# A change to a kernel

A Trainium2 kernel in raw Bass. Each change is traced through the code before it is run; then its result is given, and at the end why.

## The inputs

From the reference program:

~~~python
D_MODEL = 1024
BATCH = 1
SEQ = 256
DEPTH = 2
HEAD_DIM = 64
N_HEAD_SLOTS = D_MODEL // HEAD_DIM
MIX_WIDTH = N_HEAD_SLOTS * HEAD_DIM
HEADS_PER_MIXER = N_HEAD_SLOTS // 2
KV_HEADS = 2
GROUP = HEADS_PER_MIXER // KV_HEADS
HQ = HEADS_PER_MIXER * HEAD_DIM
KVW = KV_HEADS * HEAD_DIM
Q_BLOCK = 128
NSA_CMP_LEN = 32
NSA_CMP_STRIDE = 16
NSA_SEL_LEN = 64
NSA_SEL_TOP = 8
NSA_WINDOW = 512
NSA_FORCE = 1e4
SWA_WINDOW = 128
MOBA_BLOCK = 256
MOBA_TOP = 3
MOBA_Q_CHUNK = 32
REL_BUCKETS = 32
REL_MAX_DIST = 128
D_FF = ((8 * D_MODEL // 3 + 255) // 256) * 256
RMS_EPS = 1e-6
NEG = -1e30
AB_WIDTH = HQ + 6 * KVW + 3 * HEADS_PER_MIXER + HQ + 2 * KVW
CD_WIDTH = HQ + 2 * KVW + 3 * HQ
N_EVEN = (DEPTH + 1) // 2
N_ODD = DEPTH // 2
DEPTH_2 = 1
MIX_WIDTH_2 = D_MODEL
ATTN_WIDTH = MIX_WIDTH_2 // 2
N_Q_HEADS = ATTN_WIDTH // HEAD_DIM
N_KV_HEADS = 2
KV_WIDTH = N_KV_HEADS * HEAD_DIM
TOK_WIDTH = MIX_WIDTH_2 - ATTN_WIDTH
N_TOK_HEADS = TOK_WIDTH // HEAD_DIM
CHUNK = 128
def setup_inputs(seed=0):
    out = dict(first_inputs(seed))
    for name, value in second_inputs(seed + 1).items():
        if name != "x":
            out[name + "_2"] = value
    return out
def setup_inputs(seed=0):
    import zlib
    import numpy as np
    out = dict(_drawn_inputs(seed))
    spreads = {}
    factors = {'swa_sinks': 8.0,
     'b_ada_2': 5.744,
     'g_norm1_2': 5.083,
     'g_q_2': 8.0,
     'g_k_2': 8.0,
     'g_tok_v_2': 8.0,
     'b_s_2': 8.0,
     'g_attn_out_2': 7.397,
     'g_tok_out_2': 7.247,
     'g_norm2_2': 5.274,
     'b_conv_2': 8.0}
    for name, (base, spread) in spreads.items():
        noise = np.random.default_rng([zlib.crc32(name.encode()), seed]).standard_normal(out[name].shape)
        drawn = base * np.exp(spread * noise) if base else spread * noise
        out[name] = __import__('jax').numpy.asarray(drawn.astype(out[name].dtype))
    for name, factor in factors.items():
        out[name] = (out[name] * factor).astype(out[name].dtype)
    return out
~~~

## The kernel

This version passes the check below. Parts that the changes do not touch are left out, as marked.

~~~python
import math
from contextlib import ExitStack
import numpy as np
import concourse.bass as bass
from concourse import mybir
F32 = mybir.dt.float32
F32R = mybir.dt.float32r
ALU = mybir.AluOpType
ACT = mybir.ActivationFunctionType
AX = mybir.AxisListType.X
P = 128
D = 1024
KT = D // P
S = 256
QT = S // P
HD = 64
H = 8
# ... lines 18 to 25 left out
COPIES = 16
# ... lines 27 to 31 left out
BASE = {}
# ... lines 33 to 35 left out
    BASE[_name] = _p
# ... lines 37 to 135 left out
def build_program(nc, A):
    with ExitStack() as ctx:
        def sb(name, shape, dt=F32):
# ... lines 139 to 149 left out
        proj = sb("proj", [P, 13, S])
        acc1 = proj[:, :, :].rearrange("p a b -> p (a b)")[:, 0:MW]
        early = proj[:, :, :].rearrange("p a b -> p (a b)")[:, 0:EARLY_COLS]
        vt = sb("vt", [P, QT, 5, P])
# ... lines 154 to 176 left out
        epst = sb("epst", [P, 1])
        nm = sb("nm", [P, 48, QT])
# ... lines 179 to 188 left out
        small = sb("small", [P, 64])
        bank = [ctx.enter_context(nc.psum_tensor(f"bank{i}", [P, 512], F32)) for i in range(8)]
# ... lines 191 to 193 left out
        def param(name, rows=P):
            at, n = PARAM[name]
            return par[0:rows, at:at + n]
# ... lines 197 to 222 left out
        strips_landed = sem("strips_landed")
# ... lines 224 to 235 left out
        proj_done = sem("proj_done")
        v_turned = sem("v_turned")
        v_ready = sem("v_ready")
# ... lines 239 to 243 left out
        scores_psum = sem("scores_psum")
        neg_ready = sem("neg_ready")
        prob_ready = sem("prob_ready")
        pt_psum = sem("pt_psum")
        pt_ready = sem("pt_ready")
# ... lines 249 to 279 left out
        qk_done = sem("qk_done")
        tokv_sq = sem("tokv_sq")
        tokv_ms = sem("tokv_ms")
        tokv_rstd = sem("tokv_rstd")
        tokv_ready = sem("tokv_ready")
# ... lines 285 to 299 left out
        PROJ0 = {"ab": 0, "cd": 16, "sb": 34}
        NPROJ = {"ab": 16, "cd": 18, "sb": 14}
        VALUES = {"ab": (range(13, 16), 0), "cd": (range(13, 18), 3), "sb": (range(5, 10), 8)}
        ATT = {"ab": [(0, 5, 2, 0, 0), (8, 5, 3, 1, 0), (16, 9, 4, 2, 8)], "cd": [(24, 0, 4, 0, 0)],
# ... lines 304 to 306 left out
        def mix_src(b):
            if b < 2:
                return sn[:, b, :]
            return proj[:, 5 + 2 * (b - 2):7 + 2 * (b - 2), :].rearrange("p a s -> p (a s)")
        def slot_of(a):
            return 0 if 24 <= a < 32 else a % 2
        def slot_freed(a):
# ... lines 314 to 320 stand in the diff
        qk_rs = (sn[:, 0, :], sn[:, 1, :], pt[:, 0, 0:S])
        qk_tiles = (proj[:, 0:2, :], proj[:, 2:4, :], proj[:, 4:5, :])
        TILE0 = {"f0": 0, "f1": FT, "f2": 2 * FT}
        def mod_jobs(m):
# ... lines 325 to 330 left out
        def jobs_done(phase, e):
            if phase == "ab":
                return JOBS_AT_START + min(KT, e + 1) if e < 100 else JOBS_END[0] + min(16, (e - 100) * 2 // 3)
            at = JOBS_END[2 if phase == "cd" else 4]
            n = NPROJ[phase]
            if phase == "cd":
                return at + min(10, (e * 5 + 5) // 8)
            return at + min(n // 2, (e + 1) // 2) if e < 100 else at + min(16, n // 2 + (e - 99))
        start_slots = ([modbuf[:, :, :].rearrange("p a b -> p (a b)")[:, n * D:(n + 1) * D] for n in range(3)]
                       + [otok[:, q, :] for q in range(QT)]
                       + [vt[:, :, :, :].rearrange("p q a b -> p (q a b)")[:, 0:D]])
# ... lines 342 to 357 left out
        def wait_y(eng, phase, b):
# ... lines 359 to 362 left out
            else:
                wait_unit(eng, BASE[phase] + 3 * FT - 1)
        def bcast(ap, shape):
            return ap.broadcast_to(shape)
# ... lines 367 to 374 left out
        def _(sp):
# ... lines 376 to 404 left out
            sp.dma_start(A["table"].rearrange("b h n -> h b n"),
                         pt[0:16, 1:2, :].broadcast_to((16, COPIES, 512))).then_inc(table_out, 16)
# ... lines 407 to 409 left out
            for g in range(G):
                sp.dma_start(cw[g * HD:(g + 1) * HD, g], A["cmp_w"][0]).then_inc(cw_landed, 16)
# ... lines 412 to 414 left out
            for e in range(24):
# ... lines 416 to 420 left out
                if e == 4:
                    sp.wait_ge(misc_psum, misc["cmpk"] + 1)
                    for g in range(G):
                        sp.dma_start(cw[g * HD:(g + 1) * HD, g], A["cmp_w"][1]).then_inc(cw_landed, 16)
                if e == 9:
                    sp.wait_ge(misc_psum, misc["cmpv"] + 1)
                    sp.wait_ge(table_out, 16)
                    for a in range(P // COPIES):
                        diag = bass.AP(A["table"].tensor, P - 1 - COPIES * a,
                                       [[16 * 512 - 1, COPIES], [512, 16], [1, S]])
                        sp.dma_start(strips[COPIES * a:COPIES * (a + 1), :, :],
                                     diag).then_inc(strips_landed, 16)
# ... lines 433 to 477 left out
        def _(pool):
# ... lines 479 to 485 left out
            nc.gpsimd.memset(epst[:, :], EPS).then_inc(eps_ready, 1)
# ... lines 487 to 497 left out
            f0, cd, f1, sb0, f2 = (BASE[f] // 3 for f in ("f0", "cd", "f1", "sb", "f2"))
# ... lines 499 to 501 left out
            wait_y(pool, "ab", 3)
# ... lines 503 to 509 left out
            wait_y(pool, "cd", 3)
# ... lines 511 to 522 left out
        def _(act):
            chain = Count(act_done)
            def link(ins):
                chain.inc(ins)
                act.wait_ge(chain.sem, chain.now())
# ... lines 528 to 545 left out
            def norm_rstd(n):
                act.wait_ge(sq_used, 4 * n + 4)
                link(nc.scalar.activation(lnms[:, :], bank[6][:, 0:S], ACT.Ln, bias=epst[:, 0:1], scale=1.0 / D))
                nc.scalar.activation(rstd[:, :], lnms[:, :], ACT.Exp, scale=-0.5).then_inc(rstd_ready, 1)
# ... lines 550 to 555 left out
            def norm_a(a, split_first=False):
# ... lines 557 to 562 left out
                if a < 6:
                    for b in range(4):
# ... lines 565 to 567 left out
                        for k in range(2 * b, 2 * b + 2):
                            last = nc.scalar.activation(hH[:, k, :], tt[:, k, :], ACT.Identity,
                                                        bias=mv[:, a, k:k + 1])
# ... lines 571 to 575 left out
            def take_proj(phase, e, dst, scale=1.0, func=ACT.Copy):
                wait_unit(act, BASE[phase] + e)
                nc.scalar.activation(dst, proj_bank(phase, e)[:, 0:S], func, scale=scale).then_inc(proj_done, 1)
# ... lines 579 to 584 left out
            def exp_rows(a, buf, src_banks=None):
                act.wait_ge(neg_ready, a + 1)
                if src_banks is None:
                    cuts = ((0, P), (P, 3 * P))
                else:
                    cuts = ((0, S), (S, 2 * S))
                for q, (lo, up) in enumerate(cuts):
                    src = sn[:, buf, lo:up] if src_banks is None else src_banks[:, lo:up]
                    last = nc.scalar.activation(pr[:, buf, lo:up], src, ACT.Exp, bias=nm[:, a, q:q + 1],
                                                scale=-1.0, accum_out=sm[:, a, q:q + 1])
                last.then_inc(prob_ready, 1)
# ... lines 596 to 600 left out
            def ffn(phase, norm):
                base = BASE[phase]
                g0 = TILE0[phase]
                def step(t, i=None):
# ... lines 605 to 611 left out
                    act.wait_ge(unit_used[1], at((base + 3 * t + 1) // 3 + 1, 2))
# ... lines 613 to 615 left out
                    else:
                        row = conv[:, t] if i is None else conv[:, bass.ds(i * 2 + t, 1)].rearrange("p o c -> p (o c)")
                        for n in range(2):
                            last = nc.scalar.activation(pr[:, t % 2, n * S:(n + 1) * S], bk[:, n * S:(n + 1) * S],
                                                        ACT.Identity, bias=row[:, 4 * n + 3:4 * n + 4],
                                                        scale=row[:, 4 * n + 1:4 * n + 2])
# ... lines 622 to 627 left out
                    if t >= 2:
                        act.wait_ge(unit_used[2], at((base + 3 * (t - 2) + 2) // 3 + 1, 2))
# ... lines 630 to 637 left out
                hi.at = base + 3 * FT + 3
                nc.scalar.preload_act_table_set("natural_log_exp_and_others")
# ... lines 640 to 643 left out
            nc.scalar.preload_act_table_set("natural_log_exp_and_others")
            nc.scalar.activation(gwH[:, :, :].rearrange("p k n -> p (k n)"), param("wga"), ACT.Copy).then_inc(gw_ready, 1)
# ... lines 646 to 648 left out
            for e in range(16):
                split_upto(min(e + 5, 27))
                if e == 12:
                    act.wait_ge(cmp_sub, 1)
                    nc.scalar.activation(pr[:, 0, 0:S], sn[:, 0, 0:S], ACT.Exp, scale=-1.0).then_inc(cmp_exp, 1)
# ... lines 654 to 659 stand in the diff
                else:
                    take_value("ab", e)
                if e == 13:
# ... lines 663 to 671 stand in the diff
            oT_high(0)
            for e in range(16, 24):
                split_upto(min(e + 5, 27))
            norm_b(0, "ab")
# ... lines 676 to 679 left out
            base = BASE["cd"]
            end = base + CD_UNITS
            for e in range(18):
                split_upto(min(base + e + 5, end + 3))
                if e == 17:
                    act.wait_ge(pt_psum, 24)
                    exp_rows(24, 0)
                if e < 13:
                    scale = -0.125 if e < 4 else (0.125 if 5 <= e < 9 else 1.0)
                    take_proj("cd", e, proj[:, e, :], scale)
                else:
                    take_value("cd", e)
            for h in range(H + 1):
                if 1 <= h < H:
                    act.wait_ge(pt_psum, 24 + h)
                    exp_rows(24 + h, 0)
                if h < H:
                    act.wait_ge(zabs_ready, h + 1)
                    link(nc.scalar.activation(stick_sp[h % 2], stick_sp[h % 2], ACT.Exp, scale=-1.0))
                    nc.scalar.activation(stick_sp[h % 2], stick_sp[h % 2], ACT.Ln,
                                         bias=ones[:, 0:1]).then_inc(zlog_ready, 1)
                if h >= 1:
                    act.wait_ge(fw_ready, h)
                    nc.scalar.activation(stick_w[(h - 1) % 2], stick_w[(h - 1) % 2], ACT.Exp).then_inc(w_ready, 1)
            oT_high(4)
            for e in range(18, 27):
                split_upto(min(base + e + 5, end + 3))
            norm_b(2, "cd")
# ... lines 708 to 711 left out
            base = BASE["sb"]
            end = base + SB_UNITS
            for e in range(14):
                split_upto(min(base + e + 5, end + 3))
                if e < 5:
                    take_proj("sb", e, proj[:, e, :])
                    act.wait_ge(proj_done, PROJ0["sb"] + e + 1)
                    nc.scalar.activation(tt[:, e, :], proj[:, e, :], ACT.Square).then_inc(qk_sq, 1)
                elif e == 5:
                    take_value("sb", e)
                    act.wait_ge(qk_ms, 5)
                    for n, src in enumerate((bank[2][:, :], bank[3][:, :], bank[6][:, 0:S])):
                        dst = qk_rs[n]
                        link(nc.scalar.activation(dst, src, ACT.Ln, bias=epst[:, 0:1], scale=1.0 / HD))
                        nc.scalar.activation(dst, dst, ACT.Exp, scale=-0.5).then_inc(qk_rstd, 1)
# ... lines 727 to 739 stand in the diff
            act.wait_ge(tokms, 1)
            link(nc.scalar.activation(lnms[:, :], bank[2][:, 0:S], ACT.Ln, bias=epst[:, 0:1], scale=1.0 / 512))
            nc.scalar.activation(rstd[:, :], lnms[:, :], ACT.Exp, scale=-0.5).then_inc(tokrstd, 1)
            def mix_high(n):
# ... lines 744 to 749 left out
            for q in range(QT):
                link(nc.scalar.activation(sn[:, q, :], otok[:, q, 0:512], ACT.Square,
                                          accum_out=small[:, 48 + q:49 + q]))
            link(nc.scalar.activation(small[:, 50:52], small[:, 48:50], ACT.Ln, bias=epst[:, 0:1], scale=1.0 / 512))
            nc.scalar.activation(small[:, 52:54], small[:, 50:52], ACT.Exp, scale=-0.5).then_inc(an_in, 1)
            mix_high(2)
            mix_high(3)
            for e in range(14, 24):
                split_upto(min(base + e + 5, end + 3))
# ... lines 759 to 762 left out
        def _(dve):
            chain = Count(dve_done)
            def link(ins):
                chain.inc(ins)
                dve.wait_ge(chain.sem, chain.now())
# ... lines 768 to 783 left out
            def job(q):
# ... lines 785 to 791 left out
                if k == 0:
                    V.tensor_scalar(dst, src, cc[:, 0:1], None, ALU.mult).then_inc(mod_used, 1)
                else:
                    V.scalar_tensor_tensor(out=dst, in0=src, scalar=cc[:, k:k + 1], in1=dst,
                                           op0=ALU.mult, op1=ALU.add).then_inc(mod_used, 1)
# ... lines 797 to 817 left out
            def norm_a(a):
                n = NORMS.index(f"A{a}")
                scale = sc1[:, a, :] if a < 6 else normw[:, 10, :]
# ... lines 821 to 859 left out
            def values(phase, e):
                tiles, first = VALUES[phase]
                if e - 1 in tiles:
                    col = e - 1 - tiles[0]
                    n = first + col
                    dve.wait_ge(v_turned, n + 1)
                    V.tensor_copy(vt[:, :, col, :], bank[n % 2][:, 0:S].rearrange("p (q n) -> p q n", q=QT)
                                  ).then_inc(v_ready, 1)
            def neg_scores(a, strip, first=3e38):
                dve.wait_ge(scores_psum, a + 1)
                if a >= 2:
                    dve.wait_ge(prob_ready, slot_freed(a))
                bk = bank[4 + slot_of(a)]
                V.tensor_tensor_reduce(sn[:, slot_of(a), 0:P], bk[:, 0:P], strips[:, strip, P:S], 1.0, first,
                                       ALU.add, ALU.min, nm[:, a, 0:1])
                V.tensor_tensor_reduce(sn[:, slot_of(a), P:3 * P], bk[:, P:3 * P], strips[:, strip, :], 1.0, first,
                                       ALU.add, ALU.min, nm[:, a, 1:2]).then_inc(neg_ready, 1)
            def take_pt(a, width=384):
                dve.wait_ge(pt_psum, a + 1)
# ... lines 879 to 886 left out
            def take_o(j, a0, col, add, signal=None):
                dve.wait_ge(pv_done, a0 + H)
                for q in range(QT):
# ... lines 890 to 892 left out
                    if add:
                        tmp = sq[:, q, :].rearrange("p (h d) -> p h d", d=HD)
                        link(V.tensor_tensor(tmp, src, f, ALU.mult))
                        ins = V.tensor_tensor(dst, dst, tmp, ALU.add)
                    else:
                        ins = V.tensor_tensor(dst, src, f, ALU.mult)
# ... lines 899 to 907 left out
            def ffn(phase, m):
                base = BASE[phase]
                g0 = TILE0[phase]
                def step(t, i=None, jobs=False):
# ... lines 912 to 919 left out
                    if phase == "f2":
                        row = conv[:, t] if i is None else conv[:, bass.ds(i * 2 + t, 1)].rearrange("p o c -> p (o c)")
                        dve.wait_ge(zc_ready, at(t + 1, 2))
                        for n in range(2):
# ... lines 924 to 928 left out
                            ins = V.scalar_tensor_tensor(out=dst[:, 0:S - 1], in0=z[:, 1:S],
# ... lines 930 to 934 left out
                    V.tensor_tensor(sn[:, t % 2, S:2 * S], sn[:, t % 2, 0:S], up, ALU.mult).then_inc(af_ready, 1)
# ... lines 936 to 938 left out
                    if jobs:
# ... lines 940 to 945 left out
                        V.scalar_tensor_tensor(out=half, in0=modbuf[:, q % 2, :], scalar=cc[:, bass.ds(i, 1)],
                                               in1=half, op0=ALU.mult, op1=ALU.add).then_inc(mod_used, 1)
# ... lines 948 to 982 left out
            def compressed_input(e, n):
                dve.wait_ge(proj_done, e + 1)
                base_ap = proj[:, e, :]
                win = bass.AP(base_ap.tensor, base_ap.offset, [list(base_ap.ap[0]), [1, CLEN], [CSTR, NCMP]])
                V.tensor_tensor(sn[:, n, :].rearrange("p (l n) -> p l n", n=16)[:, :, 0:NCMP], win,
                                bcast(param("pe").unsqueeze(2), [P, CLEN, NCMP]), ALU.add).then_inc(kpe_ready, 1)
            for e in range(16):
# ... lines 990 to 1003 left out
                if e == 10:
                    take("vrep")
                    vcb = pt[:, 0, :].rearrange("p (h d) -> p h d", d=HD)
                    for g in range(G):
                        rep = bcast(bank[7][:, g * HD:(g + 1) * HD].unsqueeze(1), [P, H // G, HD])
                        hm = bcast(const("headmask")[:, g * 4:(g + 1) * 4].unsqueeze(2), [P, H // G, HD])
                        ins = V.tensor_tensor(vcb[:, g * 4:(g + 1) * 4, :], rep, hm, ALU.mult)
                    taken(ins)
                    mod_vector(0, "mod0g", 16, 24)
                if e == 11:
                    take("cscore")
                    s3 = sn[:, 0, 0:S].rearrange("p (r n) -> p r n", n=16)
                    for q in range(QT):
                        for g in range(G):
                            heads = slice(g * (H // G), (g + 1) * (H // G))
                            s4 = sn[:, 0, q * P:(q + 1) * P].rearrange("p (h n) -> p h n", n=16)[:, heads]
                            scores_ = bank[7 - g][:, q * HD:(q + 1) * HD].rearrange("p (h n) -> p h n", n=16)
                            ins = V.tensor_tensor(s4, scores_, bc[:, q, :, heads].rearrange("p n h -> p h n"), ALU.add)
                            taken(ins) if q == QT - 1 and g == G - 1 else link(ins)
                    dve.wait_ge(misc_taken, misc["cscore"] + 1)
                    link(V.tensor_reduce(cm[:, 0, :], s3, AX, ALU.min))
                    V.tensor_tensor(s3, s3, bcast(cm[:, 0, :].unsqueeze(2), [P, 16, 16]),
# ... lines 1026 to 1031 left out
                if e == 13:
                    dve.wait_ge(cmp_exp, 1)
                    p3 = pr[:, 0, 0:S].rearrange("p (r n) -> p r n", n=16)
                    link(V.tensor_reduce(cm[:, 1, :], p3, AX, ALU.add))
                    link(V.reciprocal(cm[:, 2, :], cm[:, 1, :]))
                    link(V.tensor_tensor(rg[:, :, :], cm[:, 2, :].rearrange("p (q h) -> p h q", q=QT),
                                         bcast(const("rowvalid").unsqueeze(1), [P, H, QT]), ALU.mult))
                    for q in range(QT):
                        take(f"cpt{q}")
                        taken(V.tensor_copy(sn[:, 1, q * P:(q + 1) * P], bank[7][:, 0:P]))
                if e == 14:
                    dve.wait_ge(gate_exp, 1)
                    link(V.tensor_scalar(small[:, 0:48], small[:, 0:48], 1.0, None, ALU.add))
# ... lines 1045 to 1053 stand in the diff
                    taken(V.tensor_tensor(otok[:, q, 0:512].rearrange("p (h d) -> p h d", d=HD),
                                          bank[7][:, :].rearrange("p (h d) -> p h d", d=HD),
# ... lines 1056 to 1067 stand in the diff
                if 1 <= s <= 24:
                    take_pt(s - 1)
                jobs_upto(jobs_done("ab", 100 + s))
                if s >= 10 and (s - 10) % 8 == 0 and s < 28:
                    j = (s - 10) // 8
# ... lines 1073 to 1076 left out
            dve.wait_ge(neg_ready, 24)
            V.tensor_tensor(sinkx[:, :, :], nm[:, 16:24, :], bcast(param("sinks").unsqueeze(2), [P, H, QT]),
                            ALU.add).then_inc(sink_in, 1)
            dve.wait_ge(sink_exp, 1)
            dve.wait_ge(prob_ready, 24)
            link(V.tensor_tensor(sm[:, 16:24, :], sm[:, 16:24, :], sinkx[:, :, :], ALU.add))
# ... lines 1083 to 1088 left out
            norm_a(1)
            ffn("f0", 2)
            norm_b(1, 1)
            norm_a(2)
            base = BASE["cd"]
# ... lines 1094 to 1100 stand in the diff
            mask = const("stickmask")
            def stick_in(h):
                dve.wait_ge(z_psum, h + 1)
                if h >= 2:
                    dve.wait_ge(fw_ready, h - 1)
                link(V.tensor_tensor(stick_z_buf[h % 2], bank[5][:, 0:384], mask, ALU.add))
                if h >= 2:
                    dve.wait_ge(suf_psum, h - 1)
                V.scalar_tensor_tensor(out=stick_sp[h % 2], in0=stick_z_buf[h % 2], scalar=-1.0,
                                       in1=stick_z_buf[h % 2], op0=ALU.mult, op1=ALU.max).then_inc(zabs_ready, 1)
            values("cd", 18)
            for s in range(H + 1):
                if 1 <= s < H:
                    neg_scores(24 + s, s)
                if s < H:
# ... lines 1116 to 1124 left out
                if s < H:
# ... lines 1126 to 1128 left out
            dve.wait_ge(prob_ready, 32)
            row_factor(24, None)
            take_o(0, 24, 0, False)
            dve.wait_ge(stick_pv, H)
# ... lines 1133 to 1135 left out
            for e in range(18, 27):
                split_upto(min(base + e + 5, end + 3))
                jobs_upto(min(lo.job + 1, JOBS_END[3]))
            norm_b(2, 2)
            norm_a(3)
            ffn("f1", 4)
            norm_b(3, 3)
# ... lines 1143 to 1148 stand in the diff
                values("sb", e)
                if e == 7:
                    for n, tiles in enumerate(qk_tiles):
                        flat = tiles.rearrange("p a s -> p (a s)")
                        dve.wait_ge(qk_rstd, n + 1)
                        V.scalar_tensor_tensor(out=flat, in0=flat,
                                               scalar=qgain[:, 0:1] if n < 2 else param("gqk")[:, 1:2],
                                               in1=qk_rs[n], op0=ALU.mult, op1=ALU.mult).then_inc(qk_n, 1)
                if e == 9:
                    for n, tiles in enumerate(qk_tiles):
                        w = 2 if n < 2 else 1
                        cos, sin = (bcast(const(c).unsqueeze(1), [P, w, S]) for c in ("cos", "sin"))
# ... lines 1161 to 1163 left out
                        link(V.tensor_tensor(rot, src, sin, ALU.mult))
                        link(V.tensor_tensor(tiles, tiles, cos, ALU.mult))
                        V.tensor_tensor(tiles, tiles, rot, ALU.add).then_inc(qk_done, 1)
                if e == 11:
                    dve.wait_ge(v_ready, 13)
                    for q in range(QT):
                        v2 = vt[:, q, 1:5, :].rearrange("p a b -> p (a b)")
# ... lines 1171 to 1185 stand in the diff
                if t == 0:
                    dve.wait_ge(proj_done, PROJ0["sb"] + 14)
                bs = bcast(param("bs")[:, t * P:(t + 1) * P].unsqueeze(1), [P, QT, P])
                dst = sn[:, t % 2, 0:S]
                link(V.tensor_tensor(dst.rearrange("p (c n) -> p c n", c=QT),
                                     bank[2 + t % 2][:, 0:S].rearrange("p (c n) -> p c n", c=QT), bs, ALU.add))
# ... lines 1192 to 1205 stand in the diff
            gout = param("gout")
            dve.wait_ge(tokrstd, 1)
            for b in range(2):
                for k in range(2):
                    t = 2 * b + k
                    last = V.scalar_tensor_tensor(out=proj[:, 5 + t, :], in0=proj[:, 5 + t, :],
                                                  scalar=gout[:, 4 + t:5 + t], in1=rstd[:, :],
                                                  op0=ALU.mult, op1=ALU.mult)
# ... lines 1214 to 1219 left out
            dve.wait_ge(prob_ready, 40)
# ... lines 1221 to 1225 left out
            for q in range(QT):
                V.tensor_scalar(otok[:, q, 0:512], otok[:, q, 0:512], small[:, 52 + q:53 + q], None,
                                ALU.mult).then_inc(an_out, 1)
            for b in range(2):
                dve.wait_ge(oT_psum, 8 + b + 1)
                for k in range(2):
                    last = V.tensor_scalar(sn[:, b, k * S:(k + 1) * S], bank[4 + b][:, k * S:(k + 1) * S],
                                           gout[:, 2 * b + k:2 * b + k + 1], None, ALU.mult)
# ... lines 1234 to 1236 left out
            for e in range(14, 24):
                split_upto(min(base + e + 5, end + 3))
# ... lines 1239 to 1245 left out
        def _(pe):
            mm = nc.tensor.matmul
# ... lines 1248 to 1257 left out
            def sum_squares(n, fill=None):
                if n >= 1:
                    pe.wait_ge(rstd_ready, n)
                for b in range(4):
# ... lines 1262 to 1264 left out
                    mm(bank[6][:, 0:S], ones, sq[:, b % 2, 0:S], start=(b == 0), stop=(b == 3),
                       skip_group_check=True).then_inc(sq_used, 1)
            def mod_columns(cols, acc):
                for j in cols:
                    last = mm(bank[7][:, j:j + P], acc[:, j * P:(j + 1) * P], ones, start=True, stop=True,
                              skip_group_check=True)
# ... lines 1271 to 1274 left out
            def project(phase, e, first_h=None):
                p = BASE[phase] + e
                if e >= 2:
                    pe.wait_ge(proj_done, PROJ0[phase] + e - 1)
                unit_ready(p)
                slot = p % RING
                H3 = wH[:, slot, :].rearrange("p (k n) -> p k n", k=KT)
                L3 = wL[:, slot, :].rearrange("p (k n) -> p k n", k=KT)
                out = proj_bank(phase, e)[:, 0:S]
                for k in range(KT):
                    if first_h is not None and k % 2 == 0:
                        pe.wait_ge(h_ready, first_h + k // 2 + 1)
                    last = three(out, H3[:, k], L3[:, k], hH[:, k], hL[:, k], k == 0, k == KT - 1)
                last.then_inc(unit_used[p % 3], 1)
            def turn_values(phase, e):
                tiles, first = VALUES[phase]
                if e - 1 in tiles:
                    n = first + e - 1 - tiles[0]
                    pe.wait_ge(proj_done, PROJ0[phase] + e)
                    if n - first >= 2:
                        pe.wait_ge(v_ready, n - 1)
                    for q in range(QT):
                        last = nc.tensor.transpose(bank[n % 2][:, q * P:(q + 1) * P],
                                                   sq[:, n % 2, q * P:(q + 1) * P], ident)
                    last.then_inc(v_turned, 1)
# ... lines 1300 to 1314 left out
            def transposes(a, cuts):
                pe.wait_ge(prob_ready, a + 1)
# ... lines 1317 to 1321 left out
                last.then_inc(pt_psum, 1)
            def pv(a, h, j, vcol):
# ... lines 1324 to 1330 left out
                mm(o[1], w[:, 2 * P:3 * P], v[1], start=False, stop=True, skip_group_check=True).then_inc(pv_done, 1)
# ... lines 1332 to 1354 left out
            def ffn(phase, a):
                base = BASE[phase]
# ... lines 1357 to 1405 left out
            def scores(a, h, qtile, ktile):
                r = slice((h // 4) * HD, (h // 4 + 1) * HD)
                q, k = proj[r, qtile + h % 4, :], proj[r, ktile, :]
                bk = bank[4 + slot_of(a)]
                mm(bk[:, 0:P], q[:, 0:P], k[:, 0:P], start=True, stop=True, skip_group_check=True)
                mm(bk[:, P:3 * P], q[:, P:2 * P], k, start=True, stop=True,
                   skip_group_check=True).then_inc(scores_psum, 1)
            pe.wait_ge(small_landed, 32)
            pe.wait_ge(early_landed, 16)
            mm(bank[7][0:16, :], param("reltab", REL), early_const("onehot_rel", REL), start=True,
# ... lines 1416 to 1418 left out
            for q in range(QT):
                for g in range(4):
                    last = mm(bank[7][:, q * P + g * 32:q * P + (g + 1) * 32], hot[:, g, q * P:(q + 1) * P],
                              param("relblock"), start=True, stop=True, skip_group_check=True)
# ... lines 1423 to 1429 left out
            def compress(name, n):
                pe.wait_ge(cw_landed, 32 * (n + 1))
                pe.wait_ge(kpe_ready, n + 1)
                misc_free(name)
                win = sn[:, n, :].rearrange("p (l n) -> p l n", n=16)
                for l in range(CLEN):
                    last = mm(bank[7][0:NCMP, 0:P], win[:, l, 0:NCMP], cw[:, :, l, :], start=(l == 0),
# ... lines 1437 to 1445 stand in the diff
                    compress("cmpk", 0)
                if e == 7:
                    compress("cmpv", 1)
                if e == 5:
# ... lines 1450 to 1452 left out
                if e == 9:
                    misc_free("vrep")
                    mm(bank[7][:, 0:P], const("select", NCMP), vcs[0:NCMP, :], start=True,
# ... lines 1456 to 1458 left out
                if e == 10:
                    misc_free("cscore")
                    pe.wait_ge(proj_done, 9)
                    for g in range(G):
                        mm(bank[7 - g][:, 0:P], ident, const("stickmask")[:, P:S],
                           start=True, stop=False, skip_group_check=True)
                        r = slice(g * HD, (g + 1) * HD)
                        for q in range(QT):
                            for h in range(H // G):
                                c0 = (q * (H // G) + h) * 16
                                last = mm(bank[7 - g][:, c0:c0 + NCMP], proj[r, 5 + h, q * P:(q + 1) * P],
                                          kc[r, 0:NCMP], start=False, stop=True, skip_group_check=True)
# ... lines 1471 to 1478 left out
                if e == 12:
# ... lines 1480 to 1482 left out
                                                   const("ident", 24)[:, 0:24])
                    last.then_inc(misc_psum, 1)
                    for q in range(QT):
                        misc_free(f"cpt{q}")
# ... lines 1487 to 1497 stand in the diff
            turn_values("ab", 16)
            def attention(phase):
                atts = ATT[phase]
                a0 = atts[0][0]
                n = 8 * len(atts)
                for s in range(n + 2):
                    if s < n:
                        j, h = s // 8, s % 8
                        if s == 0:
                            pe.wait_ge(proj_done, PROJ0[phase] + NPROJ[phase])
                        if s >= 2:
                            pe.wait_ge(neg_ready, a0 + s - 1)
# ... lines 1510 to 1523 stand in the diff
            attention("ab")
            turn_otok(0, 1)
            for m in range(KT):
                y_unit("ab", m, 16 + m)
            norm_sums("B0")
            norm_sums_with("A1", 1, acc0)
# ... lines 1530 to 1542 stand in the diff
                bk = bank[5]
                if h >= 1:
                    pe.wait_ge(zabs_ready, h)
# ... lines 1546 to 1551 stand in the diff
                    pe.wait_ge(fw_ready, h)
                bk, w = bank[7], stick_sp[h % 2]
                mm(bk[:, S:3 * P], const("tri"), w[:, S:3 * P], start=True, stop=True, skip_group_check=True)
                mm(bk[:, 0:S], const("tri"), w[:, 0:S], start=True, stop=False, skip_group_check=True)
                mm(bk[:, P:S], const("neg1"), w[:, S:3 * P], start=False, stop=True,
                   skip_group_check=True).then_inc(suf_psum, 1)
            def stick_out(h):
                pe.wait_ge(w_ready, h + 1)
                v = [vt[:, kt, 1 + h // 2, (h % 2) * HD:(h % 2 + 1) * HD] for kt in range(QT)]
                o = [bank[2 + q][:, h * HD:(h + 1) * HD] for q in range(QT)]
                w = stick_w[h % 2]
# ... lines 1563 to 1570 stand in the diff
                    pe.wait_ge(neg_ready, 24 + s)
                    scores(24 + s, s, 0, 4)
                    stick_z(s)
                if 1 <= s <= H:
                    if s == 1:
# ... lines 1576 to 1578 left out
                if s == 2:
                    pe.wait_ge(v_ready, VALUES["cd"][1] + 5)
# ... lines 1581 to 1583 left out
            turn_otok(4, 2)
            for m in range(KT):
                y_unit("cd", m, base + 18 + m, (unit_used[2],) if m == 7 else ())
            norm_sums("B2")
            norm_sums_with("A3", 3, acc0)
# ... lines 1589 to 1596 stand in the diff
                    pe.wait_ge(qk_sq, e)
                    out = bank[(2, 2, 3, 3, 6)[e - 1]][:, ((e - 1) % 2) * S:((e - 1) % 2 + 1) * S]
                    mm(out, const("blockones"), tt[:, e - 1, :], start=True, stop=True,
                       skip_group_check=True).then_inc(qk_ms, 1)
                if e == 8:
                    for n, tiles in enumerate(qk_tiles):
                        w = 2 if n < 2 else 1
                        pe.wait_ge(qk_n, n + 1)
                        mm(bank[(2, 3, 6)[n]][:, 0:w * S], const("rot"), tiles.rearrange("p a s -> p (a s)"),
                           start=True, stop=True).then_inc(qk_rot, 1)
            turn_values("sb", 14)
            def token_mix(t):
# ... lines 1609 to 1614 stand in the diff
                    h = 2 * t + n
                    for c in range(QT):
                        last = mm(bank[2 + t % 2][n * HD:(n + 1) * HD, c * P:(c + 1) * P],
                                  vt[:, c, 1 + t, n * HD:(n + 1) * HD], wst[:, h, :], start=True, stop=True,
                                  skip_group_check=True)
# ... lines 1620 to 1637 stand in the diff
                    token_mix(s - 1)
                if s == 6:
                    pe.wait_ge(tok_ready, 4)
                    for t in range(4):
                        last = mm(bank[2][:, 0:S], ones, sq[:, t // 2, (t % 2) * S:(t % 2 + 1) * S], start=(t == 0),
                                  stop=(t == 3))
                    last.then_inc(tokms, 1)
                if s >= 2:
                    h = s - 2
                    a = a0 + h
                    pe.wait_ge(pt_ready, a + 1)
                    g = h // 4
                    for q in range(QT):
                        for kt in range(QT):
                            last = mm(bank[q][:, h * HD:(h + 1) * HD], pt[:, a % 2, (2 * q + kt) * P:(2 * q + kt + 1) * P],
                                      vt[:, kt, 0, g * HD:(g + 1) * HD], start=(kt == 0), stop=(kt == 1),
                                      skip_group_check=True)
# ... lines 1655 to 1663 left out
            for m in range(KT):
                y_unit("sb", m, base + 14 + m, (unit_used[1], unit_used[2]) if m == 7 else ())
# ... lines 1666 to 1732 left out
    put("gtokv", np.tile(a["g_tok_v_2"], (P, 1)))
# ... lines 1734 to 1767 left out
~~~

## The check

Each version is built for the chip and then run in the instruction-level simulator with its race detector on. The run must end, and the outputs must be finite and agree with the reference within bounds. A version can fail by a data race, a semaphore race, a deadlock, NaN or inf, wrong values, a read of memory that it has not written, or a refusal by the build. The simulator fills memory that was never written with NaN and refuses most reads of bytes that still belong to an earlier tile.

## Change 1, to the kernel above

~~~diff
--- before.py
+++ after.py
@@ -314,7 +314,7 @@
             return a if 24 <= a < 32 else a - 1
         def proj_bank(phase, e):
             last = NPROJ[phase] - e
-            return bank[4 + e % 2] if last > 2 or phase == "sb" else bank[4 - last]
+            return bank[4 + e % 2] if last > 2 else bank[4 - last]
         stick_z_buf = [sq[:, n, 0:384] for n in range(2)]
         stick_sp = [otok[:, n, 512:896] for n in range(2)]
         stick_w = [pr[:, 1, 0:384], sn[:, 1, 0:384]]
@@ -654,6 +654,7 @@
                 if e == 15:
                     act.wait_ge(misc_psum, misc["cpt1"] + 1)
                     exp_rows(0, 0)
+                    exp_rows(1, 1)
                 if e < 13:
                     scale = -0.125 if e >= 5 else 1.0
                     take_proj("ab", e, proj[:, e, :], scale)
@@ -663,9 +664,8 @@
                     act.wait_ge(misc_taken, misc["gatesT"] + 1)
                     nc.scalar.activation(small[:, 0:48], gt[:, :, :].rearrange("p q n -> p (q n)"), ACT.Exp,
                                          scale=-1.0).then_inc(gate_exp, 1)
-            for a in range(1, 24):
-                if a >= 2:
-                    act.wait_ge(pt_psum, a - 1)
+            for a in range(2, 24):
+                act.wait_ge(pt_psum, a - 1)
                 exp_rows(a, a % 2)
             act.wait_ge(sink_in, 1)
             nc.scalar.activation(sinkx[:, :, :], sinkx[:, :, :], ACT.Exp).then_inc(sink_exp, 1)
@@ -727,13 +727,18 @@
                 elif e < 10:
                     take_value("sb", e, func=ACT.Gelu_apprx_tanh)
                 else:
+                    if e == 13:
+                        nc.scalar.preload_act_table_set("natural_log_exp_and_others")
+                        act.wait_ge(tokv_ms, 1)
+                        link(nc.scalar.activation(small[:, 16:32], small[:, 0:16], ACT.Ln, bias=epst[:, 0:1],
+                                                  scale=1.0 / HD))
+                        nc.scalar.activation(small[:, 32:48], small[:, 16:32], ACT.Exp, scale=-0.5
+                                             ).then_inc(tokv_rstd, 1)
+                        exp_rows(32, 0, bank[4])
+                        exp_rows(33, 1, bank[5])
                     take_proj("sb", e, proj[:, e - 5, :], func=ACT.Gelu_apprx_tanh)
             nc.scalar.preload_act_table_set("natural_log_exp_and_others")
-            exp_rows(32, 0, bank[4])
-            act.wait_ge(tokv_ms, 1)
-            link(nc.scalar.activation(small[:, 16:32], small[:, 0:16], ACT.Ln, bias=epst[:, 0:1], scale=1.0 / HD))
-            nc.scalar.activation(small[:, 32:48], small[:, 16:32], ACT.Exp, scale=-0.5).then_inc(tokv_rstd, 1)
-            for a in range(33, 40):
+            for a in range(34, 40):
                 if a >= 34:
                     act.wait_ge(pt_psum, a - 1)
                 exp_rows(a, a % 2, bank[4 + a % 2])
@@ -1045,9 +1050,6 @@
                     link(V.reciprocal(gt[:, :, :].rearrange("p q n -> p (q n)"), small[:, 0:48]))
                     link(V.tensor_tensor(rg[:, :, :], rg[:, :, :],
                                          gt[:, :, :].rearrange("p q (h j) -> p j h q", j=3)[:, 0], ALU.mult))
-                if e == 15:
-                    dve.wait_ge(strips_landed, 16 * (P // COPIES))
-                    neg_scores(0, 0)
                 if e >= 14:
                     q = e - 14
                     take(f"cpv{q}")
@@ -1056,12 +1058,16 @@
                                           bcast(rg[:, :, q:q + 1], [P, H, HD]), ALU.mult))
                 if e == 15:
                     dve.wait_ge(misc_taken, misc["cpv1"] + 1)
+                if e == 14:
+                    dve.wait_ge(strips_landed, 16 * (P // COPIES))
+                if e >= 14:
+                    neg_scores(e - 14, e - 14)
                 values("ab", e)
                 jobs_upto(jobs_done("ab", e))
             for s in range(24 + 4):
                 if s == 2:
                     values("ab", 16)
-                if 1 <= s < 24:
+                if 2 <= s < 24:
                     j = s // 8
                     strip = s % 8 + (8 if j == 2 else 0)
                     neg_scores(s, strip, nsink[:, s % 8:s % 8 + 1] if j == 2 else 3e38)
@@ -1094,7 +1100,7 @@
             end = base + CD_UNITS
             for e in range(18):
                 split_upto(min(base + e + 5, end + 3))
-                if e == 17:
+                if e == 16:
                     neg_scores(24, 0)
                 values("cd", e)
                 jobs_upto(jobs_done("cd", e))
@@ -1143,6 +1149,18 @@
             norm_a(4)
             base = BASE["sb"]
             end = base + SB_UNITS
+            def token_values():
+                dve.wait_ge(tokv_rstd, 1)
+                for q in range(QT):
+                    v3 = vt[:, q, 1:5, :].rearrange("p a b -> p (a b)").rearrange("p (h d) -> p h d", d=HD)
+                    link(V.tensor_tensor(v3, v3, bcast(small[:, 32 + 8 * q:40 + 8 * q].unsqueeze(2), [P, H, HD]),
+                                         ALU.mult))
+                    V.tensor_tensor(v3, v3, bcast(param("gtokv").unsqueeze(1), [P, H, HD]),
+                                    ALU.mult).then_inc(tokv_ready, 1)
+            def block_min(a):
+                dve.wait_ge(scores_psum, a + 1)
+                V.tensor_reduce(nm[:, a, :], bank[4 + a % 2][:, :].rearrange("p (q n) -> p q n", q=QT), AX,
+                                ALU.min).then_inc(neg_ready, 1)
             link(V.tensor_scalar(qgain[:, 0:1], param("gqk")[:, 0:1], -0.125, None, ALU.mult))
             for e in range(14):
                 split_upto(min(base + e + 5, end + 3))
@@ -1171,15 +1189,11 @@
                         link(V.tensor_tensor(sn[:, q, :], v2, v2, ALU.mult))
                     V.tensor_reduce(small[:, 0:16], sn[:, :, :].rearrange("p q (h d) -> p (q h) d", d=HD), AX,
                                     ALU.add).then_inc(tokv_ms, 1)
+                if e >= 12:
+                    block_min(20 + e)
+                if e == 13:
+                    token_values()
                 jobs_upto(jobs_done("sb", e))
-            def token_values():
-                dve.wait_ge(tokv_rstd, 1)
-                for q in range(QT):
-                    v3 = vt[:, q, 1:5, :].rearrange("p a b -> p (a b)").rearrange("p (h d) -> p h d", d=HD)
-                    link(V.tensor_tensor(v3, v3, bcast(small[:, 32 + 8 * q:40 + 8 * q].unsqueeze(2), [P, H, HD]),
-                                         ALU.mult))
-                    V.tensor_tensor(v3, v3, bcast(param("gtokv").unsqueeze(1), [P, H, HD]),
-                                    ALU.mult).then_inc(tokv_ready, 1)
             def token_mixed(t):
                 dve.wait_ge(tok_psum, t + 1)
                 u = proj[:, 5 + t, :]
@@ -1192,14 +1206,10 @@
                 link(V.tensor_tensor(u, dst, u, ALU.mult))
                 V.tensor_tensor(sq[:, t // 2, (t % 2) * S:(t % 2 + 1) * S], u, u, ALU.mult).then_inc(tok_ready, 1)
             for a in range(32, 40 + 1):
-                if a < 40:
-                    dve.wait_ge(scores_psum, a + 1)
-                    V.tensor_reduce(nm[:, a, :], bank[4 + a % 2][:, :].rearrange("p (q n) -> p q n", q=QT), AX,
-                                    ALU.min).then_inc(neg_ready, 1)
+                if 34 <= a < 40:
+                    block_min(a)
                 if a >= 33:
                     take_pt(a - 1, 512)
-                if a == 32:
-                    token_values()
                 if 33 <= a <= 36:
                     token_mixed(a - 33)
                 jobs_upto(jobs_done("sb", 99 + max(0, min(a, 38) - 33)))
@@ -1437,9 +1447,9 @@
                               stop=(l == CLEN - 1))
                 last.then_inc(misc_psum, 1)
             for e in range(16):
-                if e == 15:
-                    pe.wait_ge(proj_done, PROJ0["ab"] + 13)
-                    scores(0, 0, ATT["ab"][0][1], ATT["ab"][0][2])
+                if e >= 14:
+                    pe.wait_ge(proj_done, PROJ0["ab"] + e - 1)
+                    scores(e - 14, e - 14, ATT["ab"][0][1], ATT["ab"][0][2])
                 project("ab", e, 0 if e == 0 else None)
                 turn_values("ab", e)
                 if e == 3:
@@ -1487,11 +1497,8 @@
                         pe.wait_ge(cmp_exp, 1)
                         nc.tensor.transpose(bank[7][:, 0:P], pr[:, 0, q * P:(q + 1) * P],
                                             ident).then_inc(misc_psum, 1)
-                if e >= 14:
-                    q = e - 14
-                    if e == 15:
-                        pe.wait_ge(proj_done, PROJ0["ab"] + 14)
-                        scores(1, 1, ATT["ab"][0][1], ATT["ab"][0][2])
+                if e in (13, 14):
+                    q = e - 13
                     misc_free(f"cpv{q}")
                     mm(bank[7][:, :], sn[:, 1, q * P:(q + 1) * P], pt[:, 0, :], start=True,
                        stop=True).then_inc(misc_psum, 1)
@@ -1510,14 +1517,14 @@
                         if s >= 2:
                             scores(a0 + s, h, atts[j][1], atts[j][2])
                     if 1 <= s <= n:
-                        if s == 2 and phase == "ab":
+                        if s == 2:
                             pe.wait_ge(misc_taken, misc["cpv1"] + 1)
                         transposes(a0 + s - 1, 3)
-                    if s == 2:
-                        pe.wait_ge(v_ready, VALUES[phase][1] + len(VALUES[phase][0]))
                     if s >= 2:
                         a = s - 2
                         j, h = a // 8, a % 8
+                        if h == 0:
+                            pe.wait_ge(v_ready, VALUES[phase][1] + j + 1)
                         if j == 2 and h == 0:
                             pe.wait_ge(o_taken, 1)
                         pv(a0 + a, h, j, atts[j][3])
@@ -1530,13 +1537,6 @@
             ffn("f0", 1)
             norm_sums("B1")
             norm_sums_with("A2", 2, acc1)
-            base = BASE["cd"]
-            for e in range(18):
-                if e == 17:
-                    pe.wait_ge(proj_done, PROJ0["cd"] + 15)
-                    scores(24, 0, 0, 4)
-                project("cd", e, 8 if e == 0 else None)
-                turn_values("cd", e)
             def stick_z(h):
                 r = slice((h % 2) * HD, (h % 2 + 1) * HD)
                 q, k = proj[r, 5 + h // 2, :], proj[r, 9 + h // 2, :]
@@ -1546,6 +1546,16 @@
                 mm(bk[:, 0:S], k[:, 0:P], q, start=True, stop=True, skip_group_check=True)
                 mm(bk[:, S:3 * P], k[:, P:S], q[:, P:S], start=True, stop=True,
                    skip_group_check=True).then_inc(z_psum, 1)
+            base = BASE["cd"]
+            for e in range(18):
+                if e == 16:
+                    pe.wait_ge(proj_done, PROJ0["cd"] + 15)
+                    scores(24, 0, 0, 4)
+                if e == 17:
+                    pe.wait_ge(proj_done, PROJ0["cd"] + 16)
+                    stick_z(0)
+                project("cd", e, 8 if e == 0 else None)
+                turn_values("cd", e)
             def stick_suffix(h):
                 pe.wait_ge(sp_ready, h + 1)
                 if h >= 1:
@@ -1563,8 +1573,6 @@
                 mm(o[0], w[:, 0:P], v[0], start=True, stop=True, skip_group_check=True)
                 mm(o[1], w[:, P:S], v[0], start=True, stop=False, skip_group_check=True)
                 mm(o[1], w[:, S:3 * P], v[1], start=False, stop=True, skip_group_check=True).then_inc(stick_pv, 1)
-            pe.wait_ge(proj_done, PROJ0["cd"] + 16)
-            stick_z(0)
             turn_values("cd", 18)
             for s in range(H + 2):
                 if 1 <= s < H:
@@ -1589,8 +1597,20 @@
             ffn("f1", 3)
             norm_sums("B3")
             norm_sums_with("A4", 4, acc1)
+            def block_scores(h):
+                a = 32 + h
+                r = slice((h // 4) * HD, (h // 4 + 1) * HD)
+                q, k = proj[r, h % 4, :], proj[r, 4, :]
+                mm(bank[4 + a % 2][:, 0:S], q[:, 0:P], k, start=True, stop=True, skip_group_check=True)
+                mm(bank[4 + a % 2][:, S:2 * S], q[:, P:S], k, start=True, stop=True,
+                   skip_group_check=True).then_inc(scores_psum, 1)
             base = BASE["sb"]
             for e in range(14):
+                if e >= 12:
+                    if e == 12:
+                        pe.wait_ge(qk_done, 3)
+                    pe.wait_ge(proj_done, PROJ0["sb"] + e - 1)
+                    block_scores(e - 12)
                 project("sb", e, 16 if e == 0 else None)
                 turn_values("sb", e)
                 if 1 <= e <= 5:
@@ -1609,6 +1629,7 @@
                 if t == 0:
                     pe.wait_ge(wst_landed, 16)
                     pe.wait_ge(tokv_ready, 2)
+                    pe.wait_ge(proj_done, PROJ0["sb"] + 14)
                 if t >= 2:
                     pe.wait_ge(tok_ready, t - 1)
                 for n in range(2):
@@ -1620,18 +1641,9 @@
                 last.then_inc(tok_psum, 1)
             a0 = 32
             for s in range(H + 2):
-                if s < H:
-                    a = a0 + s
-                    r = slice((s // 4) * HD, (s // 4 + 1) * HD)
-                    q, k = proj[r, s % 4, :], proj[r, 4, :]
-                    if s == 0:
-                        pe.wait_ge(qk_done, 3)
-                        pe.wait_ge(proj_done, PROJ0["sb"] + 14)
-                    if s >= 2:
-                        pe.wait_ge(prob_ready, a - 1)
-                    mm(bank[4 + a % 2][:, 0:S], q[:, 0:P], k, start=True, stop=True, skip_group_check=True)
-                    mm(bank[4 + a % 2][:, S:2 * S], q[:, P:S], k, start=True, stop=True,
-                       skip_group_check=True).then_inc(scores_psum, 1)
+                if 2 <= s < H:
+                    pe.wait_ge(prob_ready, a0 + s - 1)
+                    block_scores(s)
                 if 1 <= s <= H:
                     transposes(a0 + s - 1, 4)
                 if 1 <= s <= 4:
~~~

### Trace

1. Inventory of the diff, in order.
- `proj_bank`: sb units 12 and 13 move from banks 4 and 5 to banks 2 and 3.
- ACT ab: `exp_rows(1, 1)` joins unit 15, and the later loop starts at a=2.
- ACT sb: at e=13 come the `tokv_rstd` pair (`small`) and `exp_rows` 32 and 33 (banks 4, 5, `pr`). The later loop starts at 34.
- DVE ab: `neg_scores(0)` at e=14 and `neg_scores(1)` at e=15, and the strips wait moves to e=14. The s loop scores from 2.
- DVE cd: `neg_scores(24, 0)` at e=16.
- DVE sb: `token_values` and `block_min` are moved, with `block_min` 32/33 at e=12/13.
- PE ab: scores 0/1 at e=14/15, cpv0/cpv1 at e=13/14.
- PE attention: `v_ready` is waited per j at h==0 instead of in full at s==2, and the cpv1 wait loses its phase test.
- PE cd: `scores(24)` at e=16, `stick_z(0)` at e=17.
- PE sb: `block_scores` 0/1 at e=12/13, and `token_mix` gains a `proj_done` wait.

2. sb banks. Unit 12 has last=2, so bank 2; unit 13 has last=1, so bank 3. Could DVE still be reading the rotation results in banks 2, 3 and 6? PE at e=12 runs `pe.wait_ge(qk_done, 3)`, and the third `qk_done` follows DVE's last rotation work at e=9. `block_scores(0)` writes bank 4 after proj_done >= 34+11 = 45, so units 0 to 10 are taken, bank 4's last user (10) included. `block_scores(1)` needs 46, so unit 11 in bank 5 is taken. Both banks are free.

3. sb waiting order. ACT at e=13 needs `tokv_ms` (DVE e=11), then neg_ready 33 and 34. DVE's `block_min(33)` needs scores_psum 34, which PE issues after ACT has taken unit 11. `token_values` needs `tokv_rstd`, which ACT increments before `exp_rows(32...)`. PE's unit 13 needs units through 11. No cycle appears. The `small` pair is linked, so Exp reads a finished Ln.

4. sb waits removed with the old s==0 block: `qk_done` reappears at e=12. `proj_done` 48 reappears in `token_mix(0)`, before PE overwrites bank 2 (unit 12), and it covers bank 3 (unit 13) for t=1. `block_scores(2)` reuses bank 4 after prob_ready 33, which is a=32 exponentiated. `block_scores(7)` waits for 38, a=37, bank 5. ACT a=34 reuses `pr` slot 0 after pt_psum 33. These counts agree.

5. cd. `scores(24)` goes to bank 4 after proj_done 31, units 0 to 14; unit 14 was bank 4's last. `stick_z(0)` goes to bank 5 after 32, unit 15. Units 16 and 17 use banks 2 and 3. DVE waits at e=16 for scores that PE issues before project(16), and PE's turn at e=16 (n=5) needs v_ready 4, supplied by DVE at e=14. That closes.

6. ab scores. At e=14 PE needs proj_done 13, so unit 12 has left bank 4; at e=15 it needs 14, so unit 13 has left bank 5. DVE's `neg_scores(1, 1)` overwrites `sn[:, 1, 0:384]`, where cpv reads `sn[:, 1, 0:256]`. DVE took cpv1 before it, so PE has finished reading. `neg_scores(0)` overwrites `sn[:, 0]`, whose ACT reader was covered by `cmp_exp`. `exp_rows(0, 0)` overwrites `pr[:, 0]` after cpt1 and after DVE's linked reduce.

7. ab misc order: gatesT, cpt0, cpt1 at PE e=12, then cpv0 at 13 and cpv1 at 14. `misc_free("cpv0")` needs DVE e=13; `misc_free("cpv1")` needs the take in DVE e=14, which precedes `neg_scores(0)`. The scores at PE e=14 are issued before cpv1 anyway. Both sides advance.

8. Attention's value wait. The old line at s==2 demanded v_ready 0+3 = 3 before the first `pv`. The new one demands 1 for j=0, 2 for j=1, 3 for j=2. As to `vt` the vcol values 0, 1, 2 match: column j has landed at count j+1. Does the old wait also protect something else? The value transposes use `bank[n % 2]`: n=0 bank 0, n=1 bank 1, n=2 bank 0 again. DVE drains n=2 in `values("ab", 16)`, called at DVE s==2, with `V.tensor_copy(vt[:, :, col, :], bank[n % 2][:, 0:S]...)`.

9. Which banks does `pv` write for j=0? Its destination lines are left out. The cd phase narrows it: `stick_out` holds banks 2 and 3, scores hold 4, z holds 5, the suffix holds 7, while `take_o(0, 24, 0, False)` collects j=0 output over eight heads. The transposes need a bank too, leaving 0 and 1 as the pair. In ab, the `o_taken` wait only at j==2 fits two alternating pairs, with j=0 on the same pair. This is inference, but the printed uses leave little else.

10. Run it by hand.
- PE: `turn_values("ab", 16)` writes bank 0 cols 0:256 (v_ready >= 1 lets it start). At s=1 `transposes(0)`. At s=2: neg_ready >= 1, `scores(2)`, cpv1 taken, `transposes(1)` on prob_ready 2, v_ready >= 1, then `pv(0)`, whose probabilities are DVE's `take_pt(0)`.
- DVE: s=1 runs `take_pt(0)`, then `jobs_upto`, then at s=2 `values("ab", 16)` reads bank 0.

Does any PE wait before `pv(0)` cover that DVE read? neg_ready 1 is DVE e=14; prob_ready 2 follows DVE e=15; misc_taken cpv1 is DVE e=15; pt_ready 1 is DVE s=1; v_ready 1 is DVE e=14. All precede the copy in DVE's order. Nothing orders the copy with `pv(0)`. PE may write bank 0, head 0's columns 0:64, while DVE still reads cols 0:256 of it, or before. The Trainium skill's PSUM page says that TensorE writing and VectorE reading one bank and quadrant together is a collision which the hardware does not arbitrate.

11. Could later waits rescue it? The first wait that needs n=2's drain is v_ready 3 at j=2, sixteen heads late. neg_ready 3, from DVE s=2 after the copy, is needed only at PE s=4. So `pv(0)` at s=2 is exposed. n=1 in bank 1 is safe, since DVE drains it at e=15 before `take_pt(0)`.

12. Weighing. Everything else traced closes. The narrowed `v_ready` wait follows the data columns of `vt` but drops the protection of bank 0's contents. The race detector should find the unordered PE write and DVE read in the ab phase. Wrong values for the third value tile would be a consequence met later. The forecast is a data race; the remaining doubt is the hidden destination of `pv`.

Verdict before the run: it fails with a data race (chance of passing: 12 in 100).

### Result

The version failed with a data race.

~~~text
PsumBankConflict: PSUM bank conflict (core 0): PE WRITE(bank0) and the earlier DVE READ(bank0) both use PSUM bank 0, partitions 0-31, and nothing orders them: the earlier instruction is DVE instruction #100 and engine PE is only synchronized with DVE instructions through #99.
Prior Instruction I-2461 : DVE TensorCopy wait:S[v_turned]>=3 out=[dt.float32@vt_set+256:[[1280, 128], [640, 2], [1, 128]]] in=[dt.float32@bank0_set:[[512, 128], [1, 256]]]  update:S[v_ready]++1
Current Instruction I-4518 :  PE Matmult wait:S[pt_ready]>=1 out=[dt.float32@bank0_set:[[512, 128], [1, 64]]] in=[dt.float32@vt_set:[[1280, 128], [1, 64]], dt.float32@pt_set:[[1024, 128], [1, 128]]] start_tensor_calc=True stop_tensor_calc=True tile_size=(128, 128) tile_position=(0, 0) 
~~~

## Trying a fix

Step 10 found it: the PE write of `bank0` columns 0:64 is `pv(0)`; DVE instruction #100 is the third value copy, but `j + 1` orders PE only through #99. Repair: count 3 before the first `pv`, at the narrowed wait, since bank 0, not `vt`, is exposed.

~~~diff
--- before.py
+++ after.py
@@ -1524,6 +1524,6 @@
                         a = s - 2
                         j, h = a // 8, a % 8
-                        if h == 0:
-                            pe.wait_ge(v_ready, VALUES[phase][1] + j + 1)
+                        if s == 2:
+                            pe.wait_ge(v_ready, VALUES[phase][1] + len(VALUES[phase][0]))
                         if j == 2 and h == 0:
                             pe.wait_ge(o_taken, 1)
~~~

`v_ready` reaches 3 only after the copy from bank 0, so the first `pv` follows it, and the later heads inherit that order. No cycle arises: `turn_values("ab", 16)` and `transposes(0)` precede the wait, and DVE reaches the copy at s == 2 needing only those. The cd and sb moves also trace clean, but left-out buffer users, such as those of `pr` and `sn`, could hide a second fault. Chance of passing: 86 in 100.

The patched version passed the check.

The run confirms that waiting for 3 orders `pv(0)` after the copy and that no second fault stops the check; the patched version was not run on a chip. The patch cures the fault. It takes back the narrowed wait, so `pv(0)` can no longer run before that copy. Moving `values("ab", 16)` ahead of the DVE loop would likely serve as well, untested. "needing only those" passes over `jobs_upto`, whose waits are left out. The try is wrong that `j + 1` orders PE through #99: count 1 is raised by the first value copy, at DVE e=14, well before the third. Most likely the wait for `pt_ready` >= 1, which the reported matmul carries and which the left-out end of `take_pt(0)` should raise, is what brings PE to #99.

## Why change 1 failed

The deciding rule comes from the message: two engines' accesses to the same partitions of one PSUM bank that nothing orders are refused. Before the change, PE's wait at s == 2 for the full value count signalled both that `vt` was filled and that the bank was drained. On the chip the result could be wrong whenever the two accesses overlap in time, and an early write would corrupt the value tile.

The trace in hindsight. Steps 8 and 10 decided it and hold, reaching the reported pair by the real cause. Step 11 is false in one place: it says "The first wait that needs n=2's drain is v_ready 3 at j=2, sixteen heads late" and puts the need for neg_ready 3 "only at PE s=4". At PE s=3, `transposes(2)` waits for prob_ready 3, which follows ACT's wait for neg_ready 3, raised by DVE after the copy. The exposure therefore ends at s=3; `pv(0)` at s=2 stays exposed. Step 9 inferred the hidden destination of `pv`; the message settles bank 0 for `pv(0)`. Step 7 placed gatesT from left-out lines.

To carry over. When a wait on a completion count is narrowed to the data a consumer reads, check whether the dropped counts also released a PSUM bank that the consumer's engine then touches, or another buffer that it overwrites, and follow the other waits transitively to see whether one covers that release.
